# A change to a kernel

A Trainium2 kernel in raw Bass. Each change is traced through the code before it is run; then its result is given, and at the end why.

## The inputs

From the reference program:

~~~python
D_MODEL = 1024
BATCH = 1
SEQ = 256
DEPTH = 1
HEAD_DIM = 64
N_Q_HEADS = D_MODEL // HEAD_DIM
N_KV_HEADS = N_Q_HEADS // 4
Q_PER_KV = N_Q_HEADS // N_KV_HEADS
ATTN_WIDTH = N_Q_HEADS * HEAD_DIM
KV_WIDTH = N_KV_HEADS * HEAD_DIM
WINDOW = 128
ATTN_BLOCK = 128
ROPE_THETA = 10000.0
CONV_WIDTH = D_MODEL
CONV_KERNEL = 3
N_BRANCH = 2
IN_WIDTH = ATTN_WIDTH + 2 * KV_WIDTH + 3 * CONV_WIDTH + N_BRANCH * D_MODEL
N_EXPERTS = 32
TOP_K = 4
D_FF = D_MODEL
SWIGLU_LIMIT = 7.0
SWIGLU_ALPHA = 1.702
MOE_BLOCK = 128
RMS_EPS = 1e-5
kernel_name = "hybrid_swa_shortconv_moe_block"
_drawn_inputs = setup_inputs
def setup_inputs(seed: int = 0) -> dict:
    key = jax.random.key(seed)
    ks = jax.random.split(key, 20)
    f32 = jnp.float32
    nrm = lambda k, shape, s: jax.random.normal(k, shape, f32) * s
    L = DEPTH
    return {
        "x": nrm(ks[0], (BATCH, SEQ, D_MODEL), 1.0),
        "g_mix": 1.0 + nrm(ks[1], (L, D_MODEL), 0.02),
        "w_in": nrm(ks[2], (L, D_MODEL, IN_WIDTH), D_MODEL ** -0.5),
        "b_in": nrm(ks[3], (L, IN_WIDTH), 0.02),
        "sinks": nrm(ks[4], (L, N_Q_HEADS), 0.5),
        "w_conv": nrm(ks[5], (L, CONV_KERNEL, CONV_WIDTH), CONV_KERNEL ** -0.5),
        "w_attn_o": nrm(ks[6], (L, ATTN_WIDTH, D_MODEL), ATTN_WIDTH ** -0.5),
        "w_conv_o": nrm(ks[7], (L, CONV_WIDTH, D_MODEL), CONV_WIDTH ** -0.5),
        "w_out": nrm(ks[8], (L, D_MODEL, D_MODEL), D_MODEL ** -0.5),
        "g_ffn": 1.0 + nrm(ks[9], (L, D_MODEL), 0.02),
        "w_router": nrm(ks[10], (L, D_MODEL, N_EXPERTS), D_MODEL ** -0.5),
        "b_router": nrm(ks[11], (L, N_EXPERTS), 0.01),
        "w_gate": nrm(ks[12], (L, N_EXPERTS, D_MODEL, D_FF), D_MODEL ** -0.5),
        "b_gate": nrm(ks[13], (L, N_EXPERTS, D_FF), 0.02),
        "w_up": nrm(ks[14], (L, N_EXPERTS, D_MODEL, D_FF), D_MODEL ** -0.5),
        "b_up": nrm(ks[15], (L, N_EXPERTS, D_FF), 0.02),
        "w_down": nrm(ks[16], (L, N_EXPERTS, D_FF, D_MODEL), D_FF ** -0.5),
        "b_down": nrm(ks[17], (L, N_EXPERTS, D_MODEL), 0.02),
        "g_final": 1.0 + nrm(ks[18], (D_MODEL,), 0.02),
    }
def setup_inputs(seed=0):
    import zlib
    import numpy as np
    out = dict(_drawn_inputs(seed))
    spreads = {}
    factors = {'sinks': 4.911, 'b_gate': 6.776, 'b_up': 8.0, 'b_down': 6.53, 'g_final': 2.902}
    for name, (base, spread) in spreads.items():
        noise = np.random.default_rng([zlib.crc32(name.encode()), seed]).standard_normal(out[name].shape)
        drawn = base * np.exp(spread * noise) if base else spread * noise
        out[name] = __import__('jax').numpy.asarray(drawn.astype(out[name].dtype))
    for name, factor in factors.items():
        out[name] = (out[name] * factor).astype(out[name].dtype)
    return out
~~~

## The kernel

This version passes the check below. Parts that the changes do not touch are left out, as marked.

~~~python
from contextlib import ExitStack
import concourse.bass as bass
import numpy as np
from concourse import mybir
F32 = mybir.dt.float32
F32R = mybir.dt.float32r
BF16 = mybir.dt.bfloat16
I32 = mybir.dt.int32
U32 = mybir.dt.uint32
ALU = mybir.AluOpType
ACT = mybir.ActivationFunctionType
AX = mybir.AxisListType
P = 128
D = 1024
KB = D // P
T = 256
TT = T // P
HD = 64
NQ = D // HD
NKV = NQ // 4
NE = 32
TOPK = 4
EPS = 1e-5
LIMIT, ALPHA = 7.0, 1.702
CW = 64
CAP = 64
NJ = T * TOPK // CAP - 1
NK = T // CAP - 1
NEVER = 999.0
MASKED = -3.0e38
PW = 256
NIN = 6 * NKV + 2
NP1 = NIN + 12
RING1 = 3
RUN = 4
RUNS = KB // RUN
RING = 32 // RUN
AREAS = RUN // 2
PHYS = [2, 3, 4, 5, 1, 0, 6, 7]
EP = 3 * RUNS
UNROLL = 4
assert EP * UNROLL % RING == 0 and NE % UNROLL == 0
C_ID, C_TRI, C_ONE, C_M0, C_M1 = 0, 128, 256, 384, 512
C_IOTA = 768
C_COS, C_SIN = 832, 1088
C_COL = 1344
C_UP = 1346
C_SEL = 1410
C_W = 1442
def shape_constants():
    c = np.zeros((P, C_W), np.float32)
    p = np.arange(P)
    c[:, C_ID:C_ID + P] = np.eye(P)
    c[:, C_TRI:C_TRI + P] = p[:, None] < p[None, :]
# ... lines 55 to 70 left out
    def __init__(self, eng, sem):
        self.eng, self.sem, self.n, self.base = eng, sem, 0, 0
    def link(self, ins):
        ins.then_inc(self.sem, 1)
        self.n += 1
        self.eng.wait_ge(self.sem, self.base + self.n)
    def begin_loop(self, i, per_turn):
        self.at, self.per_turn, self.before = self.n, per_turn, self.base
        self.base = self.before + i * per_turn
    def end_loop(self, turns):
        assert self.n - self.at == self.per_turn, (self.n - self.at, self.per_turn)
        self.base = self.before
        self.n = self.at + self.per_turn * turns
def hybrid_block(nc, A, out):
    ctx = ExitStack()
    with ctx:
        def sb(name, shape, dt=F32):
            return ctx.enter_context(nc.sbuf_tensor(name, shape, dt))
        def sem(name):
            return ctx.enter_context(nc.semaphore(name))
        ring_at = -(-nc.sbuf_base // 32) * 32
        ring = sb("ring", [P, RING, RUN * D])
        cst = sb("cst", [P, C_W])
        xres = sb("xres", [P, TT, D])
        normed_at = -(-nc.sbuf_base // 32) * 32
        normed = sb("normed", [P, TT, D])
# ... lines 97 to 100 left out
        gbc = sb("gbc", [P, D])
# ... lines 102 to 105 left out
        work = sb("work", [P, 5120])
# ... lines 107 to 111 left out
        small = sb("small", [P, 64])
        G = sb("G", [P, TT, CW], BF16)
# ... lines 114 to 120 left out
        psum = ctx.enter_context(nc.psum_tensor("psum", [P, 8, 512], F32))
        def slot(s):
            return ring[:, s // AREAS, (s % AREAS) * KB * PW:(s % AREAS + 1) * KB * PW]
        def parts(name, at, shape):
            return nc.alloc_sbuf_tensor_at(name, shape, F32R, offset=at)
        def at_slot(s):
            return ring_at + s * KB * PW * 4
# ... lines 128 to 139 left out
        V = ph1[:, 512:1024].rearrange("p (a c) -> p a c", a=TT)
# ... lines 141 to 151 left out
        Gw = work[:, 0:256].rearrange("p (t h c) -> p t h c", t=TT, h=2)
        S = work[:, 256:512]
        xe = work[:, 512:1024].rearrange("p (k c) -> p k c", k=KB)
        gm = work[:, 1024:1536]
        sg = work[:, 1536:2048]
        uc = work[:, 2048:2560]
        act = work[:, 2560:3072]
        act_runs = act.rearrange("p (h i r) -> p h i r", i=P, r=RUN)
        aT = work[:, 3072:3584].rearrange("p (k c) -> p k c", k=KB)
        bdn = normed[0:NE, 0, :]
        bias = work[0:3 * NE, 0:2048].rearrange("p (m n) -> p m n", m=2)
        ysb = work[:, 3584:4096]
        onehot = work[:, 4096:4352].rearrange("p (t k e) -> p t k e", t=TT, k=TOPK)
        lg = work[:, 4352:4416].rearrange("p (t e) -> p t e", t=TT)
        top8 = work[:, 4416:4432].rearrange("p (t k) -> p t k", t=TT)
        topf = work[:, 4432:4448].rearrange("p (t k) -> p t k", t=TT)
        topw = work[:, 4448:4456].rearrange("p (t k) -> p t k", t=TT)
        tops = work[:, 4456:4458]
        topi = sb("topi", [P, TT, 8], U32)
        more = work[:, 4608:4608 + NK * NE]
        bv = ph1[:, 2688:2688 + PW]
        wT = sb("wT", [NE, T])
        Gr = work[:, 4712:4840].rearrange("p (t c) -> p t c", t=TT)
        slot_r = work[:, 4840:4904]
        posT = work[0:NE, 4096:4096 + T]
# ... lines 177 to 182 left out
        ident, tri, ones = cst[:, C_ID:C_ID + P], cst[:, C_TRI:C_TRI + P], cst[:, C_ONE:C_ONE + P]
# ... lines 184 to 188 left out
        weights_used = sem("weights_used")
# ... lines 190 to 193 left out
        ssq_ready, ms_ready, rstd_ready, normed_ready = (sem("ssq_ready"), sem("ms_ready"), sem("rstd_ready"),
                                                         sem("normed_ready"))
# ... lines 196 to 212 left out
                                                                  sem("mid_ready"), sem("low_ready"))
        Gr_ready, slot_r_done, slot_r_ready = sem("Gr_ready"), sem("slot_r_done"), sem("slot_r_ready")
        shifted_ready, topexp_ready, M_ready, ranks_ready = (sem("shifted_ready"), sem("topexp_ready"),
                                                             sem("M_ready"), sem("ranks_ready"))
        nov_ready, wgt_ready, wT_turned, wT_ready = (sem("nov_ready"), sem("wgt_ready"), sem("wT_turned"),
                                                     sem("wT_ready"))
        G_ready, Gw_ready, gathered, xe_ready = sem("G_ready"), sem("Gw_ready"), sem("gathered"), sem("xe_ready")
        gmin_ready, sig_ready, act_ready = sem("gmin_ready"), sem("sig_ready"), sem("act_ready")
        act_turned, aT_ready, S_turned, S_ready, ysb_ready, scattered = (
            sem("act_turned"), sem("aT_ready"), sem("S_turned"), sem("S_ready"), sem("ysb_ready"), sem("scattered"))
        ov_pe, ov_dve = sem("ov_pe"), sem("ov_dve")
        bdn_in = sem("bdn_in")
        gfin_in, x2_ready, out_ready, out_done = sem("gfin_in"), sem("x2_ready"), sem("out_ready"), sem("out_done")
        def pieces(w):
            return w.rearrange("(k p) n -> p k n", p=P)
        w_in, w_ao, w_co, w_o = (pieces(A[n][0]) for n in ("w_in", "w_attn_o", "w_conv_o", "w_out"))
        experts = [A[n].rearrange("l e (p h r) n -> (l e) p h r n", p=P, r=RUN) for n in ("w_up", "w_gate")]
        experts.append(A["w_down"].rearrange("l e (h p r) n -> (l e) p h r n", p=P, r=RUN))
        KCOL, VCOL = D // PW, D // PW + 1
        first = (D + 512) // PW
        CB, CC, CX, GA, GC = (first + 4 * n for n in range(5))
        body_cols = [0, CC, CX, CB, GA, GC]
        def phys(r):
            return PHYS[r]
        block = ctx.enter_context(nc.Block())
        @block.sync
        def _(sp):
            def load1(s, src):
                sp.dma_start(slot(s).rearrange("p (k n) -> p k n", k=KB), src).then_inc(piece_full[s], 16)
            sp.dma_start(xres[:, :, :], A["x"][0].rearrange("(t p) d -> p t d", p=P)).then_inc(x_in, 16)
            load1(0, w_in[:, :, KCOL * PW:(KCOL + 1) * PW])
            load1(1, w_in[:, :, VCOL * PW:(VCOL + 1) * PW])
            load1(2, w_in[:, :, 0:PW])
            def slot_split(n):
                sp.wait_ge(wL0_ready, n + (1 - RING1))
                sp.wait_ge(wL1_ready, n + (1 - RING1))
            ahead = [(0, 1), (0, 2), (0, 3), (0, 4), (0, 5), (1, 0)]
            with sp.Fori(0, NKV - 1) as i:
# ... lines 251 to 257 left out
            for nth, src in enumerate(tail):
                if nth == 7:
                    sp.wait_ge(o_ready, NKV)
                    for m, name in enumerate(("b_up", "b_gate")):
                        for part in range(3):
                            sp.dma_start(bias[part * NE:(part + 1) * NE, m, :], A[name][0]).then_inc(bias_in, 16)
                slot_split(n)
                load1(n % RING1, src)
                n += 1
            def load_expert(e, c, wait):
                for r in range(EP):
                    s = phys((c * EP + r) % RING)
                    wait(r, s)
                    src = experts[r // RUNS][bass.ds(e, 1), :, r % RUNS, :, :]
                    sp.dma_start(ring[:, s, :], src.rearrange("a p r n -> p (a r n)")).then_inc(slot_full[s], 16)
            def expert_turn(it, first):
                for c in range(UNROLL):
                    def wait(r, s):
                        p = c * EP + r
                        if not (first and p < RING):
                            sp.wait_ge(weights_used, it * (UNROLL * EP) + (p + 1 - RING))
                        else:
                            for area in range(s * AREAS, (s + 1) * AREAS):
                                if area < RING1:
                                    slot_split(max(n for n in range(NP1) if n % RING1 == area) + RING1)
                                elif area < 12:
                                    sp.wait_ge(blocks_done, 2 * (NIN + 2 * NKV))
                                    sp.wait_ge(merged_ready, NKV)
                                else:
                                    sp.wait_ge(blocks_done, 2 * NP1)
                    load_expert(it * UNROLL + c, c, wait)
            expert_turn(0, True)
            with sp.Fori(1, NE // UNROLL) as it:
                expert_turn(it, False)
            sp.wait_ge(nov_ready, 1)
            nov = sp.value_load(novt[0:1, 0:1], min_val=0, max_val=NJ)
            with sp.If(nov > 0):
                sp.wait_ge(ov_dve, 3)
                with sp.Fori(0, nov) as j:
                    sp.wait_ge(scattered, j + (NE + 1))
                    e = sp.value_load(eid[0:1, bass.ds(j, 1)], min_val=0, max_val=NE - 1)
                    load_expert(e, 0, lambda r, s: None)
            sp.wait_ge(out_ready, 2)
            sp.dma_start(out[0].rearrange("(t p) d -> p t d", p=P), normed[:, :, :]).then_inc(out_done, 16)
            sp.wait_ge(out_done, 16)
        @block.tensor
        def _(pe):
            def bank(b, lo=0, n=512):
                return psum[:, b, lo:lo + n]
            def project_T(b, n, par, src):
                high, low = src
                for m in range(2):
                    pe.wait_ge((wL0_ready, wL1_ready)[m], n + 1)
                    for k in range(KB):
                        for w, x in ((wH, low), (wH, high), (wL, high)):
                            mm = pe.matmul(bank(b, m * T, T), w[:, par, m, k, :], x[:, k, :],
                                           start=(k == 0 and x is low), stop=(k == KB - 1 and w is wL))
                    mm.then_inc(blocks_done, 1)
            def project(b, n, par, src):
                high, low = src
                pe.wait_ge(wL0_ready, n + 1)
                pe.wait_ge(wL1_ready, n + 1)
                for t in range(TT):
                    for k in range(KB):
                        for x, w in ((low, wH), (high, wH), (high, wL)):
                            mm = pe.matmul(bank(b, t * PW, PW).rearrange("p (m n) -> p m n", m=2),
                                           x[:, k, t * P:(t + 1) * P], w[:, par, :, k, :],
                                           start=(k == 0 and x is low), stop=(k == KB - 1 and w is wL))
                mm.then_inc(blocks_done, 2)
            def turn_normed(done):
                for k in range(KB):
                    for t in range(TT):
                        tr = pe.transpose(bank(3 + k // 2, (k % 2) * T + t * P, P), normed[:, t, k * P:(k + 1) * P], ident)
                    if k % 2:
                        tr.then_inc(done, 1)
            pe.wait_ge(cst_in, 16)
            pe.wait_ge(par_in, 64)
            pe.transpose(bank(7, 0, 92), params[:, :], ident[0:92, 0:92]).then_inc(par_turned, 1)
            pe.wait_ge(normed_ready, 2)
            turn_normed(x_turned)
# ... lines 338 to 341 left out
            with pe.Fori(0, NKV) as i:
# ... lines 343 to 349 left out
                for m in range(2):
                    mm = pe.matmul(psum[:, 4 + m, :].rearrange("p (h s) -> p h s", h=2), q[:, m, P:2 * P],
                                   kz[:, bass.ds(i, 1), :, :].rearrange("p a h s -> p (a h) s"), start=True, stop=True)
                mm.then_inc(scores_ready, 1)
                project_T(1, i * 6 + 4, 0, (hH, hL))
                pe.wait_ge(raw_ready, i + 2)
# ... lines 356 to 392 left out
            def turn_x1(i):
                pe.wait_ge(x1_ready, i + 1)
                if i == 3:
                    pe.wait_ge(xT_ready, 1)
                for k in range(2):
                    for t in range(TT):
                        at = i * PW + k * P
                        tr = pe.transpose(bank(3 + i % 3, k * T + t * P, P), xres[:, t, at:at + P], ident)
                tr.then_inc(x1_turned, 1)
            def route(i):
                pe.wait_ge(xT_ready, i + 1)
                for k in range(2 * i, 2 * i + 2):
                    for t in range(TT):
                        mm = pe.matmul(bank(7 - t, 0, NE), xT[:, k, t * P:(t + 1) * P], wr[:, k, :],
                                       start=(k == 0), stop=(k == KB - 1))
                if i == NKV - 1:
                    mm.then_inc(logits_ready, 1)
# ... lines 410 to 427 left out
            pe.matmul(bank(7, 128, NE), one16, Mb[:, 0, :], start=True, stop=False)
            pe.matmul(bank(7, 128, NE), one16, Mb[:, 1, :], start=False, stop=True).then_inc(ranks_ready, 1)
            def gather(nth):
                pe.wait_ge(G_ready, nth + 1)
                for k in range(KB):
                    for t in range(TT):
                        for part in range(3):
                            mm = pe.matmul(bank(6, k * CW, CW), h2b[:, part, t, k * P:(k + 1) * P], G[:, t, :],
                                           start=(t == 0 and part == 0), stop=(t == TT - 1 and part == 2))
                mm.then_inc(gathered, 1)
            def spread_r(nth, b=7):
                pe.wait_ge(Gr_ready, nth + 1)
                for t in range(TT):
                    mm = pe.matmul(bank(b, 256, CW), ones, Gr[:, t, :], start=(t == 0), stop=(t == TT - 1))
                mm.then_inc(slot_r_done, 1)
            def wide(b, src, c, first_r, uses, bias_of):
                if bias_of is not None:
                    for h in range(2):
                        pe.matmul(psum[64 * h:64 * h + 64, b, :], chosen[:, :], bias3[:, bias_of, h * 512:(h + 1) * 512],
                                  start=True, stop=False, tile_position=(0, 64 * h))
                for r in range(first_r, first_r + RUNS):
                    s = phys((c * EP + r) % RING)
                    pe.wait_ge(slot_full[s], uses(c * EP + r))
                    w = ring[:, s, :].rearrange("p (k n) -> p k n", k=RUN)
                    for k2 in range(RUN):
                        k = RUN * (r % RUNS) + k2
                        for h in range(2):
                            mm = pe.matmul(psum[64 * h:64 * h + 64, b, :], src[:, k, :], w[:, k2, h * 512:(h + 1) * 512],
                                           start=(bias_of is None and k == 0), stop=(k == KB - 1),
                                           tile_position=(0, 64 * h))
                    mm.then_inc(weights_used, 1)
            def scatter(nth, chunk):
                pe.wait_ge(ysb_ready, chunk)
                pe.wait_ge(S_ready, chunk)
                for t in range(TT):
                    for h in range(2):
                        mm = pe.matmul(bank(2 * t + h), S[64 * h:64 * h + 64, t * P:(t + 1) * P],
                                       ysb[64 * h:64 * h + 64, :], start=False, stop=False, skip_group_check=True,
                                       tile_position=(64 * h, 0))
                mm.then_inc(scattered, 1)
            def turn_weights(j):
                pe.wait_ge(Gw_ready, j + 1)
                for t in range(TT):
                    tr = pe.transpose(bank(4, t * P, P), Gw[:, t, :, :].rearrange("p h c -> p (h c)"), ident)
                tr.then_inc(S_turned, 1)
            def turn_act(j):
                pe.wait_ge(act_ready, j + 1)
                for b in range(4):
                    tr = pe.transpose(bank(5, b * P, P), act_runs[:, b // RUN, :, b % RUN], ident)
                tr.then_inc(act_turned, 1)
            def spread_down_bias():
                pe.wait_ge(wgt_ready, 1)
                for t in range(TT):
                    tr = pe.transpose(bank(6, t * P, P)[0:NE], wgt[:, t, 0:NE], ident)
                tr.then_inc(wT_turned, 1)
                pe.wait_ge(wT_ready, 1)
                pe.wait_ge(bdn_in, 16)
                pe.wait_ge(x1_ready, NKV)
                for t in range(TT):
                    for h in range(2):
                        mm = pe.matmul(bank(2 * t + h), wT[:, t * P:(t + 1) * P], bdn[:, h * 512:(h + 1) * 512], start=True,
                                       stop=False, skip_group_check=True)
                mm.then_inc(scattered, 1)
            def expert(j, c, uses):
                pe.wait_ge(xe_ready, j + 1)
                pe.wait_ge(picked, j + 1)
                if j is not first_expert:
                    pe.wait_ge(S_ready, j)
                wide(4, xe, c, 0, uses, 0)
                wide(5, xe, c, RUNS, uses, 1)
                if j is first_expert:
                    spread_down_bias()
                else:
                    scatter(j, j)
                gather(j + 1)
                spread_r(j + 1)
                turn_act(j)
                turn_weights(j)
                pe.wait_ge(aT_ready, j + 1)
                wide(7, aT, c, 2 * RUNS, uses, None)
            pe.wait_ge(low_ready, NKV)
            gather(0)
            pe.wait_ge(bias_rest, 2)
            spread_r(0, 5)
            first_expert = 0
            for c in range(UNROLL):
                expert(c, c, lambda p: 16 * (p // RING + 1))
            first_expert = None
            with pe.Fori(1, NE // UNROLL) as it:
                def uses(p):
                    return it * (16 * UNROLL * EP // RING) + 16 * (p // RING + 1)
                for c in range(UNROLL):
# ... lines 520 to 523 left out
            with pe.If(nov > 0):
# ... lines 525 to 527 left out
                for t in range(TT):
                    mm = pe.matmul(psum[0:NE, 6, 256:257], Mf[:, t, :], cst[:, C_ONE:C_ONE + 1], start=(t == 0),
                                   stop=(t == TT - 1))
                mm.then_inc(ov_pe, 1)
                pe.wait_ge(ov_dve, 1)
                pe.matmul(psum[0:NE, 6, 300:301], tri[0:NE, 0:NE], ovn, start=True, stop=True).then_inc(ov_pe, 1)
                pe.wait_ge(ov_dve, 2)
                pe.matmul(psum[0:1, 6, 320:320 + NJ], cst[0:NE, C_COL:C_COL + 1], ovE, start=True, stop=True)
                for t in range(TT):
                    pe.matmul(bank(6, 352 + t * NJ, NJ), wT[:, t * P:(t + 1) * P], ovE, start=True, stop=True)
                for t in range(TT):
                    pe.matmul(bank(6, 352 + (2 + t) * NJ, NJ), posT[:, t * P:(t + 1) * P], ovE, start=True, stop=False)
                    mm = pe.matmul(bank(6, 352 + (2 + t) * NJ, NJ), ones[0:NE, :], ovK, start=False, stop=True)
                mm.then_inc(ov_pe, 1)
                with pe.Fori(0, nov) as j:
                    def uses(p):
                        return j * 16 + 16 * (NE * EP // RING + 1)
                    gather(j + (NE + 1))
# ... lines 546 to 556 left out
        def _(act_e):
# ... lines 558 to 567 left out
            def square_sums(col):
                for t in range(TT):
                    nc.scalar.activation(normed[:, t, :], xres[:, t, :], ACT.Square,
                                         accum_out=small[:, col + t:col + t + 1]).then_inc(ssq_ready, 1)
            def split_high(n, s, uses, par, fresh=False):
                act_e.wait_ge(piece_full[s], uses)
                for m in range(2):
                    if not fresh:
                        act_e.wait_ge(blocks_done, n * 2 + (m - 3))
                    nc.scalar.copy(wH[:, par, m, :, :],
                                   slot(s).rearrange("p (k n) -> p k n", k=KB)[:, :, m * P:(m + 1) * P],
                                   ).then_inc(wH_ready, 1)
            def split_high_in_turn(i, c):
                split_high(i * 6 + (2 + c), (2 + c) % RING1, i * 32 + 16 * ((2 + c) // RING1 + 1), c % 2)
# ... lines 582 to 660 left out
            def cut_high(i):
                act_e.wait_ge(xg_ready, i + 1)
                at = slice(32 * i, 32 * i + 32)
                nc.scalar.copy(h2k[:, 0, :, at], xg[:, i % 2].rearrange("p t k i -> p (t k) i")).then_inc(high_ready, 1)
            def cut_mid(i):
                act_e.wait_ge(rest_ready, i + 1)
                at = slice(32 * i, 32 * i + 32)
                nc.scalar.copy(h2k[:, 1, :, at], xg[:, i % 2].rearrange("p t k i -> p (t k) i")).then_inc(mid_ready, 1)
            def copy_r(nth, b=7):
                act_e.wait_ge(slot_r_done, nth + 1)
                nc.scalar.copy(slot_r, psum[:, b, 256:256 + CW]).then_inc(slot_r_ready, 1)
            for i in range(NKV):
# ... lines 673 to 676 left out
                for t in range(TT):
                    nc.scalar.activation(squares[TT * i + t], xres[:, t, i * PW:(i + 1) * PW], ACT.Square,
                                         accum_out=small[:, 12 + 4 * t + i:13 + 4 * t + i]).then_inc(ssq_ready, 1)
                cut_high(i)
                if i < NKV - 1:
# ... lines 682 to 685 left out
            act_e.wait_ge(blocks_done, 2 * NP1)
            act_e.dma_start(bdn, A["b_down"][0]).then_inc(bdn_in, 16)
            act_e.dma_start(gbc[:, :], A["g_final"].rearrange("(a d) -> a d", a=1).partition_broadcast(P)).then_inc(gfin_in, 16)
            act_e.wait_ge(shifted_ready, 1)
            nc.scalar.activation(topw, topw, ACT.Exp).then_inc(topexp_ready, 1)
            def take_act(j):
                act_e.wait_ge(act_turned, j + 1)
                nc.scalar.copy(aT.rearrange("p (h b) c -> p b h c", h=2),
                               psum[:, 5, :].rearrange("p (b h c) -> p b h c", b=4, h=2)).then_inc(aT_ready, 1)
            def take_y(used):
                act_e.wait_ge(weights_used, used)
                nc.scalar.copy(ysb, psum[:, 7, :]).then_inc(ysb_ready, 1)
            def squash(j):
                act_e.wait_ge(gmin_ready, j + 1)
                nc.scalar.activation(sg, gm, ACT.Sigmoid, scale=ALPHA).then_inc(sig_ready, 1)
            copy_r(0, 5)
            act_e.wait_ge(wT_turned, 1)
            nc.scalar.copy(wT[:, :], psum[0:NE, 6, 0:256]).then_inc(wT_ready, 1)
            with act_e.Fori(0, NE // UNROLL) as it:
                for c in range(UNROLL):
                    j = it * UNROLL + c
                    squash(j)
                    copy_r(j + 1)
                    take_act(j)
                    take_y(it * (UNROLL * EP) + (c + 1) * EP)
            act_e.wait_ge(nov_ready, 1)
            nov = act_e.value_load(novt[0:1, 0:1], min_val=0, max_val=NJ)
            with act_e.If(nov > 0):
                with act_e.Fori(0, nov) as j:
                    copy_r(j + (NE + 1))
                    squash(j + NE)
                    take_act(j + NE)
                    take_y(j * EP + (NE + 1) * EP)
            act_e.wait_ge(x2_ready, 1)
            square_sums(48)
        @block.vector
        def _(dve):
            v = nc.vector
            steps = Steps(dve, dve_step)
            def ms(col):
                v.tensor_scalar(small[:, col + 2:col + 4], small[:, col:col + 2], 1.0 / D, EPS, ALU.mult,
                                ALU.add).then_inc(ms_ready, 1)
            def rotate(dst):
                for quarter in range(4):
                    a, b = 32 * quarter, 32 * (quarter ^ 1)
                    ins = v.tensor_copy(swp[a:a + 32, :, :], raw[b:b + 32, :, :])
                steps.link(ins)
                cos = cst[:, C_COS:C_COS + T].unsqueeze(1).broadcast_to([P, 2, T])
                sin = cst[:, C_SIN:C_SIN + T].unsqueeze(1).broadcast_to([P, 2, T])
                v.tensor_tensor(dst, raw, cos, ALU.mult)
                steps.link(v.tensor_tensor(swp, swp, sin, ALU.mult))
                v.tensor_tensor(dst, dst, swp, ALU.add).then_inc(rotated, 1)
            def split_low(n, par):
                dve.wait_ge(wH_ready, n * 2 + 2)
                s = (n if isinstance(n, int) else par[0]) % RING1
                p2 = n % 2 if isinstance(n, int) else par[1]
                v.tensor_tensor(wL[:, p2, 1, :, :], slot(s).rearrange("p (k n) -> p k n", k=KB)[:, :, P:2 * P],
                                wH[:, p2, 1, :, :].bitcast(F32), ALU.subtract).then_inc(wL1_ready, 1)
            def split_low_in_turn(i, c):
                split_low(i * 6 + (2 + c), (2 + c, c % 2))
# ... lines 746 to 748 left out
            v.memset(wgt[:, :, NE:NE + 1], 0.0)
            v.tensor_copy(pick[:, :], cst[0:3 * NE, C_SEL:C_SEL + NE]).then_inc(pick_ready, 1)
            steps.link(v.tensor_copy(tri16[:, :], cst[:, C_TRI:C_TRI + 2 * P]))
            dve.wait_ge(ssq_ready, 2)
            ms(0)
            dve.wait_ge(rstd_ready, 1)
            for t in range(TT):
                v.tensor_scalar(normed[:, t, :], xres[:, t, :], small[:, 4 + t:5 + t], None, ALU.mult).then_inc(normed_ready, 1)
            dve.wait_ge(par_turned, 1)
            v.tensor_copy(parT[:, :], psum[:, 7, 0:92]).then_inc(par_ready, 1)
            dve.wait_ge(par_ready, 1)
            for k in range(KB):
                dve.wait_ge(hH_ready, 2 * (k // 2) + 2)
                v.scalar_tensor_tensor(hL[:, k, :], psum[:, 3 + k // 2, (k % 2) * T:(k % 2 + 1) * T], g1T[:, k:k + 1],
                                       hH[:, k, :].bitcast(F32), ALU.mult, ALU.subtract).then_inc(hT_ready, 1)
                if k == 1:
                    split_low(0, None)
# ... lines 766 to 771 left out
            v.tensor_tensor(V, psum[:, 6, :].rearrange("p (t c) -> p t c", t=TT), bv.unsqueeze(1).broadcast_to([P, TT, PW]),
                            ALU.add).then_inc(bank6_read, 1)
            with dve.Fori(0, NKV) as i:
                steps.begin_loop(i, 10)
# ... lines 776 to 850 left out
            def scale_x1(i):
                if i >= 2:
                    dve.wait_ge(low_ready, i - 1)
                dve.wait_ge(x1_ready, i + 1)
                for t in range(TT):
                    at = slice(i * PW, (i + 1) * PW)
                    ins = v.tensor_tensor(xg[:, i % 2, t].rearrange("p k i -> p i k"),
                                          xres[:, t, at].rearrange("p (i k) -> p i k", k=KB),
                                          gbc[:, at].rearrange("p (i k) -> p i k", k=KB), ALU.mult)
                ins.then_inc(xg_ready, 1)
            def rest_of(i):
                dve.wait_ge(high_ready, i + 1)
                dve.wait_ge(xg_ready, i + 1)
                flat = xg[:, i % 2].rearrange("p t k i -> p (t k) i")
                v.tensor_tensor(flat, flat, h2k[:, 0, :, 32 * i:32 * i + 32], ALU.subtract).then_inc(rest_ready, 1)
# ... lines 866 to 907 left out
            steps.link(v.tensor_scalar(pos[:, :, 0:NE], pos[:, :, 0:NE], NEVER, None, ALU.add))
            def one_hot(nth, table, at):
                if not isinstance(nth, int):
                    dve.wait_ge(gathered, nth)
                for t in range(TT):
                    ins = v.tensor_scalar(G[:, t, :], iota, table[:, t, at], None, ALU.is_equal)
                ins.then_inc(G_ready, 1)
                if not isinstance(nth, int):
                    dve.wait_ge(slot_r_done, nth)
                for t in range(TT):
                    ins = v.tensor_scalar(Gr[:, t, :], iota, table[:, t, at], small[:, 10 + t:11 + t], ALU.is_equal, ALU.mult)
                ins.then_inc(Gr_ready, 1)
# ... lines 920 to 930 left out
            ins.then_inc(wgt_ready, 1)
            def one_hot_weights(j, table, weights, at):
                for t in range(TT):
                    ins = v.tensor_scalar(Gw[:, t, :, :], iota.unsqueeze(1).broadcast_to([P, 2, CW]), table[:, t, at],
                                          weights[:, t, at], ALU.is_equal, ALU.mult)
                ins.then_inc(Gw_ready, 1)
            def swiglu(j, used):
                dve.wait_ge(weights_used, used + RUNS)
                v.tensor_scalar(uc, psum[:, 4, :], LIMIT, -LIMIT, ALU.min, ALU.max)
                dve.wait_ge(weights_used, used + 2 * RUNS)
                v.tensor_scalar(gm, psum[:, 5, :], LIMIT, None, ALU.min).then_inc(gmin_ready, 1)
                dve.wait_ge(gmin_ready, j + 1)
                v.scalar_tensor_tensor(uc, uc, 1.0, gm, ALU.add, ALU.mult)
                dve.wait_ge(sig_ready, j + 1)
                steps.link(v.tensor_copy(small[:, 60:61], small[:, 0:1]))
                v.tensor_tensor(act, uc, sg, ALU.mult).then_inc(act_ready, 1)
            def take_weights(j):
                dve.wait_ge(S_turned, j + 1)
                v.tensor_copy(S, psum[:, 4, 0:256]).then_inc(S_ready, 1)
            def take_xe(nth):
                dve.wait_ge(gathered, nth + 1)
                dve.wait_ge(slot_r_ready, nth + 1)
                v.tensor_tensor(xe, psum[:, 6, :].rearrange("p (k c) -> p k c", k=KB),
                                slot_r.unsqueeze(1).broadcast_to([P, KB, CW]), ALU.mult).then_inc(xe_ready, 1)
            take_xe(0)
            steps.link(v.tensor_copy(cnt[:, :], psum[:, 7, 128:128 + NE]))
            for k in range(NK):
                ins = v.tensor_scalar(more[:, k * NE:(k + 1) * NE], cnt[:, :], float((k + 1) * CAP), None, ALU.is_gt)
            steps.link(ins)
            steps.link(v.tensor_reduce(small[:, 54:55], more[:, :], AX.X, ALU.add))
            v.tensor_copy(novt[:, :], small[:, 54:55]).then_inc(nov_ready, 1)
            with dve.Fori(0, NE // UNROLL) as it:
                steps.begin_loop(it, UNROLL)
                for c in range(UNROLL):
                    j = it * UNROLL + c
# ... lines 966 to 972 left out
            with dve.If(nov > 0):
# ... lines 974 to 977 left out
                steps.link(ins)
                v.tensor_reduce(ovn, ovF, AX.X, ALU.add).then_inc(ov_dve, 1)
                dve.wait_ge(ov_pe, 2)
                v.tensor_copy(ovo, psum[0:NE, 6, 300:301])
                v.memset(ovE, 0.0)
                steps.link(v.memset(ovK, 0.0))
                for k in range(NK):
# ... lines 985 to 987 left out
                    steps.link(v.scalar_tensor_tensor(ovK, ovR, float(-CAP * (k + 1)), ovK, ALU.mult, ALU.add))
                v.tensor_copy(small[:, 61:62], small[:, 0:1]).then_inc(ov_dve, 1)
                dve.wait_ge(ov_pe, 3)
                v.tensor_copy(wgtO, psum[:, 6, 352:352 + 2 * NJ].rearrange("p (t j) -> p t j", t=TT))
                v.tensor_copy(posO, psum[:, 6, 352 + 2 * NJ:352 + 4 * NJ].rearrange("p (t j) -> p t j", t=TT))
                v.tensor_copy(eid[:, :], psum[0:1, 6, 320:320 + NJ]).then_inc(ov_dve, 1)
                dve.wait_ge(ov_dve, 3)
                at0 = steps.n
                with dve.Fori(0, nov) as j:
                    steps.begin_loop(j, 1)
                    one_hot(j + (NE + 1), posO, bass.ds(j, 1))
                    one_hot_weights(j + NE, posO, wgtO, bass.ds(j, 1))
                    take_xe(j + (NE + 1))
                    swiglu(j + NE, j * EP + NE * EP)
                    take_weights(j + NE)
                    steps.base = steps.before
            dve.wait_ge(scattered, nov + (NE + 1))
            for t in range(TT):
                ins = v.tensor_tensor(xres[:, t, :], psum[:, 2 * t:2 * t + 2, :].rearrange("p h n -> p (h n)"), xres[:, t, :], ALU.add)
            ins.then_inc(x2_ready, 1)
            dve.wait_ge(ssq_ready, 2 + 2 * NKV + 2)
            ms(48)
            dve.wait_ge(rstd_ready, 3)
            dve.wait_ge(gfin_in, 16)
            for t in range(TT):
                v.scalar_tensor_tensor(normed[:, t, :], xres[:, t, :], small[:, 52 + t:53 + t], gbc[:, :], ALU.mult,
                                       ALU.mult).then_inc(out_ready, 1)
        @block.gpsimd
        def _(pool):
            g = nc.gpsimd
            def rstd(nth, col):
                pool.wait_ge(ms_ready, nth)
                g.tensor_tensor(small[:, col + 4:col + 6], small[:, col + 2:col + 4],
                                cst[:, C_COL + 1:C_COL + 2].broadcast_to([P, 2]), ALU.pow).then_inc(rstd_ready, 1)
            g.memset(kz, 0.0).then_inc(kz_ready, 1)
            pool.wait_ge(cst_in, 16)
            rstd(1, 0)
            def split_low(n, s, par):
                pool.wait_ge(wH_ready, n * 2 + 1)
                g.tensor_tensor(wL[:, par, 0, :, :], slot(s).rearrange("p (k n) -> p k n", k=KB)[:, :, 0:P],
                                wH[:, par, 0, :, :].bitcast(F32), ALU.subtract).then_inc(wL0_ready, 1)
            for n in range(3):
                split_low(n, n, n % 2)
            with pool.Fori(0, NKV) as i:
                for c in range(1, 7):
                    split_low(i * 6 + (2 + c), (2 + c) % RING1, c % 2)
                    if c == 2:
                        pool.wait_ge(bank6_read, i + 1)
                        g.tensor_copy(vcur, V[:, :, bass.ds(i * HD, HD)]).then_inc(vcur_ready, 1)
                    if c == 5:
                        pool.wait_ge(zH_ready, i + 1)
                        g.tensor_tensor(zL[:, bass.ds(i * 2, 2), :], ycv, zH[:, bass.ds(i * 2, 2), :].bitcast(F32),
                                        ALU.subtract).then_inc(zL_ready, 1)
            def low_of(i):
                pool.wait_ge(mid_ready, i + 1)
                at = slice(32 * i, 32 * i + 32)
                g.tensor_tensor(h2k[:, 2, :, at], xg[:, i % 2].rearrange("p t k i -> p (t k) i"), h2k[:, 1, :, at],
                                ALU.subtract).then_inc(low_ready, 1)
            for n in range(NIN + 1, NP1):
                split_low(n, n % RING1, n % 2)
                if n > NIN + 2 * NKV + 1:
                    low_of(n - NIN - 2 * NKV - 2)
                if n == NIN + 4:
                    pool.wait_ge(bias_cut, 1)
                    g.tensor_tensor(bias[0:2 * NE], bias[0:2 * NE], bias3[0:2 * NE, :, :], ALU.subtract).then_inc(bias_rest, 1)
                if n == NIN + 9:
                    pool.wait_ge(bias_cut, 2)
                    pool.wait_ge(bias_rest, 1)
                    g.tensor_tensor(bias3[0:NE, :, :], bias[0:NE], bias3[0:NE, :, :], ALU.subtract).then_inc(bias_rest, 1)
            low_of(NKV - 2)
            rstd(2, 6)
            low_of(NKV - 1)
            def choose(e, nth):
                pool.wait_ge(gathered, nth)
                g.tensor_copy(chosen[:, :], pick[:, bass.ds(e, 1)].broadcast_to([3 * NE, CW])).then_inc(picked, 1)
            pool.wait_ge(pick_ready, 1)
            with pool.Fori(0, NE) as j:
                choose(j, j + 1)
            pool.wait_ge(nov_ready, 1)
            nov = pool.value_load(novt[0:1, 0:1], min_val=0, max_val=NJ)
            with pool.If(nov > 0):
                pool.wait_ge(ov_dve, 3)
                with pool.Fori(0, nov) as j:
                    e = pool.value_load(eid[0:1, bass.ds(j, 1)], min_val=0, max_val=NE - 1)
                    choose(e, j + (NE + 2))
            rstd(3, 48)
_INS = ["x", "g_mix", "w_in", "b_in", "sinks", "w_conv", "w_attn_o", "w_conv_o", "w_out", "g_ffn", "w_router", "b_router",
        "w_gate", "b_gate", "w_up", "b_up", "w_down", "b_down", "g_final"]
def kernel(**inputs):
    import concourse.bacc as _bacc
    from concourse.bass_utils import run_bass_kernel_spmd as _run
    nc = _bacc.Bacc("TRN2", target_bir_lowering=False, num_devices=1)
    arrays, args = {}, {}
    given = {name: np.ascontiguousarray(inputs[name]) for name in _INS}
    given["constants"] = shape_constants()
    for name, a in given.items():
        arrays[f"in_{name}"] = a
        args[name] = nc.dram_tensor(f"in_{name}", a.shape, mybir.dt.from_np(a.dtype), kind="ExternalInput").ap()
    out = nc.dram_tensor("out_0", (1, T, D), F32, kind="ExternalOutput").ap()
    hybrid_block(nc, args, out)
    r = _run(nc, [arrays], core_ids=[0])
    return r.results[0]["out_0"]
~~~

## The check

Each version is built for the chip and then run in the instruction-level simulator with its race detector on. The run must end, and the outputs must be finite and agree with the reference within bounds. A version can fail by a data race, a semaphore race, a deadlock, NaN or inf, wrong values, a read of memory that it has not written, or a refusal by the build. The simulator fills memory that was never written with NaN and refuses most reads of bytes that still belong to an earlier tile.

## Change 1, to the kernel above

~~~diff
--- before.py
+++ after.py
@@ -39,6 +39,8 @@
 PHYS = [2, 3, 4, 5, 1, 0, 6, 7]
 EP = 3 * RUNS
 UNROLL = 4
+SSQ0 = 2 + 2 * NKV
+RSTD0 = 2
 assert EP * UNROLL % RING == 0 and NE % UNROLL == 0
 C_ID, C_TRI, C_ONE, C_M0, C_M1 = 0, 128, 256, 384, 512
 C_IOTA = 768
@@ -161,6 +163,7 @@
         bdn = normed[0:NE, 0, :]
         bias = work[0:3 * NE, 0:2048].rearrange("p (m n) -> p m n", m=2)
         ysb = work[:, 3584:4096]
+        ysq = work[:, 0:2048].rearrange("p (b n) -> p b n", b=2 * TT)
         onehot = work[:, 4096:4352].rearrange("p (t k e) -> p t k e", t=TT, k=TOPK)
         lg = work[:, 4352:4416].rearrange("p (t e) -> p t e", t=TT)
         top8 = work[:, 4416:4432].rearrange("p (t k) -> p t k", t=TT)
@@ -222,7 +225,8 @@
             sem("act_turned"), sem("aT_ready"), sem("S_turned"), sem("S_ready"), sem("ysb_ready"), sem("scattered"))
         ov_pe, ov_dve = sem("ov_pe"), sem("ov_dve")
         bdn_in = sem("bdn_in")
-        gfin_in, x2_ready, out_ready, out_done = sem("gfin_in"), sem("x2_ready"), sem("out_ready"), sem("out_done")
+        gfin_in, x2g_ready, out_done = sem("gfin_in"), sem("x2g_ready"), sem("out_done")
+        out_ready = [sem(f"out_ready{t}") for t in range(TT)]
         def pieces(w):
             return w.rearrange("(k p) n -> p k n", p=P)
         w_in, w_ao, w_co, w_o = (pieces(A[n][0]) for n in ("w_in", "w_attn_o", "w_conv_o", "w_out"))
@@ -294,12 +298,13 @@
             with sp.If(nov > 0):
                 sp.wait_ge(ov_dve, 3)
                 with sp.Fori(0, nov) as j:
-                    sp.wait_ge(scattered, j + (NE + 1))
+                    sp.wait_ge(ysb_ready, j + NE)
                     e = sp.value_load(eid[0:1, bass.ds(j, 1)], min_val=0, max_val=NE - 1)
                     load_expert(e, 0, lambda r, s: None)
-            sp.wait_ge(out_ready, 2)
-            sp.dma_start(out[0].rearrange("(t p) d -> p t d", p=P), normed[:, :, :]).then_inc(out_done, 16)
-            sp.wait_ge(out_done, 16)
+            for t in range(TT):
+                sp.wait_ge(out_ready[t], 1)
+                sp.dma_start(out[0, t * P:(t + 1) * P, :], normed[:, t, :]).then_inc(out_done, 16)
+            sp.wait_ge(out_done, 16 * TT)
         @block.tensor
         def _(pe):
             def bank(b, lo=0, n=512):
@@ -461,10 +466,9 @@
                 pe.wait_ge(S_ready, chunk)
                 for t in range(TT):
                     for h in range(2):
-                        mm = pe.matmul(bank(2 * t + h), S[64 * h:64 * h + 64, t * P:(t + 1) * P],
-                                       ysb[64 * h:64 * h + 64, :], start=False, stop=False, skip_group_check=True,
-                                       tile_position=(64 * h, 0))
-                mm.then_inc(scattered, 1)
+                        pe.matmul(bank(2 * t + h), S[64 * h:64 * h + 64, t * P:(t + 1) * P],
+                                  ysb[64 * h:64 * h + 64, :], start=False, stop=False, skip_group_check=True,
+                                  tile_position=(64 * h, 0)).then_inc(scattered, 1)
             def turn_weights(j):
                 pe.wait_ge(Gw_ready, j + 1)
                 for t in range(TT):
@@ -485,22 +489,25 @@
                 pe.wait_ge(x1_ready, NKV)
                 for t in range(TT):
                     for h in range(2):
-                        mm = pe.matmul(bank(2 * t + h), wT[:, t * P:(t + 1) * P], bdn[:, h * 512:(h + 1) * 512], start=True,
-                                       stop=False, skip_group_check=True)
-                mm.then_inc(scattered, 1)
+                        pe.matmul(bank(2 * t + h), ident, xres[:, t, h * 512:(h + 1) * 512], start=True, stop=False,
+                                  skip_group_check=True)
+                        pe.matmul(bank(2 * t + h), wT[:, t * P:(t + 1) * P], bdn[:, h * 512:(h + 1) * 512], start=False,
+                                  stop=False, skip_group_check=True).then_inc(scattered, 1)
             def expert(j, c, uses):
                 pe.wait_ge(xe_ready, j + 1)
                 pe.wait_ge(picked, j + 1)
                 if j is not first_expert:
                     pe.wait_ge(S_ready, j)
                 wide(4, xe, c, 0, uses, 0)
-                wide(5, xe, c, RUNS, uses, 1)
                 if j is first_expert:
                     spread_down_bias()
                 else:
-                    scatter(j, j)
+                    pe.wait_ge(ysb_ready, j)
                 gather(j + 1)
                 spread_r(j + 1)
+                wide(5, xe, c, RUNS, uses, 1)
+                if j is not first_expert:
+                    scatter(j, j)
                 turn_act(j)
                 turn_weights(j)
                 pe.wait_ge(aT_ready, j + 1)
@@ -704,10 +711,11 @@
             with act_e.Fori(0, NE // UNROLL) as it:
                 for c in range(UNROLL):
                     j = it * UNROLL + c
+                    copy_r(j + 1)
                     squash(j)
-                    copy_r(j + 1)
                     take_act(j)
                     take_y(it * (UNROLL * EP) + (c + 1) * EP)
+            act_e.wait_ge(ysb_ready, NE)
             act_e.wait_ge(nov_ready, 1)
             nov = act_e.value_load(novt[0:1, 0:1], min_val=0, max_val=NJ)
             with act_e.If(nov > 0):
@@ -716,8 +724,13 @@
                     squash(j + NE)
                     take_act(j + NE)
                     take_y(j * EP + (NE + 1) * EP)
-            act_e.wait_ge(x2_ready, 1)
-            square_sums(48)
+            for b in range(2 * TT):
+                act_e.wait_ge(scattered, nov * 4 + (4 * NE + b + 1))
+                nc.scalar.activation(ysq[:, b, :], psum[:, b, :], ACT.Square, scale=D ** -0.5,
+                                     accum_out=small[:, 44 + b:45 + b]).then_inc(ssq_ready, 1)
+            act_e.wait_ge(rstd_ready, RSTD0 + 1)
+            act_e.wait_ge(x2g_ready, 2)
+            nc.scalar.activation(normed[:, 0, :], normed[:, 0, :], ACT.Copy, scale=small[:, 52:53]).then_inc(out_ready[0], 1)
         @block.vector
         def _(dve):
             v = nc.vector
@@ -947,9 +960,10 @@
             def take_weights(j):
                 dve.wait_ge(S_turned, j + 1)
                 v.tensor_copy(S, psum[:, 4, 0:256]).then_inc(S_ready, 1)
-            def take_xe(nth):
-                dve.wait_ge(gathered, nth + 1)
+            def take_xe(nth, used=None):
                 dve.wait_ge(slot_r_ready, nth + 1)
+                if used is not None:
+                    dve.wait_ge(weights_used, used)
                 v.tensor_tensor(xe, psum[:, 6, :].rearrange("p (k c) -> p k c", k=KB),
                                 slot_r.unsqueeze(1).broadcast_to([P, KB, CW]), ALU.mult).then_inc(xe_ready, 1)
             take_xe(0)
@@ -1001,17 +1015,24 @@
                     swiglu(j + NE, j * EP + NE * EP)
                     take_weights(j + NE)
                     steps.base = steps.before
-            dve.wait_ge(scattered, nov + (NE + 1))
-            for t in range(TT):
-                ins = v.tensor_tensor(xres[:, t, :], psum[:, 2 * t:2 * t + 2, :].rearrange("p h n -> p (h n)"), xres[:, t, :], ALU.add)
-            ins.then_inc(x2_ready, 1)
-            dve.wait_ge(ssq_ready, 2 + 2 * NKV + 2)
-            ms(48)
-            dve.wait_ge(rstd_ready, 3)
             dve.wait_ge(gfin_in, 16)
-            for t in range(TT):
-                v.scalar_tensor_tensor(normed[:, t, :], xres[:, t, :], small[:, 52 + t:53 + t], gbc[:, :], ALU.mult,
-                                       ALU.mult).then_inc(out_ready, 1)
+            def times_gain(b):
+                dve.wait_ge(ssq_ready, SSQ0 + b + 1)
+                t, at = b // 2, slice((b % 2) * 512, (b % 2 + 1) * 512)
+                v.tensor_tensor(normed[:, t, at], psum[:, b, :], gbc[:, at], ALU.mult).then_inc(x2g_ready, 1)
+            def mean_square(t):
+                dve.wait_ge(ssq_ready, SSQ0 + 2 * t + 2)
+                v.tensor_scalar(small[:, 48 + t:49 + t], small[:, 44 + 2 * t:45 + 2 * t], small[:, 45 + 2 * t:46 + 2 * t], EPS,
+                                ALU.add, ALU.add).then_inc(ms_ready, 1)
+            times_gain(0)
+            mean_square(0)
+            times_gain(1)
+            times_gain(2)
+            mean_square(1)
+            times_gain(3)
+            dve.wait_ge(rstd_ready, RSTD0 + 2)
+            dve.wait_ge(x2g_ready, 4)
+            v.tensor_scalar(normed[:, 1, :], normed[:, 1, :], small[:, 53:54], None, ALU.mult).then_inc(out_ready[1], 1)
         @block.gpsimd
         def _(pool):
             g = nc.gpsimd
@@ -1058,19 +1079,24 @@
             rstd(2, 6)
             low_of(NKV - 1)
             def choose(e, nth):
-                pool.wait_ge(gathered, nth)
+                if nth is not None:
+                    pool.wait_ge(act_turned, nth)
                 g.tensor_copy(chosen[:, :], pick[:, bass.ds(e, 1)].broadcast_to([3 * NE, CW])).then_inc(picked, 1)
             pool.wait_ge(pick_ready, 1)
-            with pool.Fori(0, NE) as j:
-                choose(j, j + 1)
+            choose(0, None)
+            with pool.Fori(1, NE) as j:
+                choose(j, j)
             pool.wait_ge(nov_ready, 1)
             nov = pool.value_load(novt[0:1, 0:1], min_val=0, max_val=NJ)
             with pool.If(nov > 0):
                 pool.wait_ge(ov_dve, 3)
                 with pool.Fori(0, nov) as j:
                     e = pool.value_load(eid[0:1, bass.ds(j, 1)], min_val=0, max_val=NE - 1)
-                    choose(e, j + (NE + 2))
-            rstd(3, 48)
+                    choose(e, j + NE)
+            for t in range(TT):
+                pool.wait_ge(ms_ready, RSTD0 + t + 1)
+                g.tensor_tensor(small[:, 52 + t:53 + t], small[:, 48 + t:49 + t], cst[:, C_COL + 1:C_COL + 2],
+                                ALU.pow).then_inc(rstd_ready, 1)
 _INS = ["x", "g_mix", "w_in", "b_in", "sinks", "w_conv", "w_attn_o", "w_conv_o", "w_out", "g_ffn", "w_router", "b_router",
         "w_gate", "b_gate", "w_up", "b_up", "w_down", "b_down", "g_final"]
 def kernel(**inputs):
~~~

### Trace

1. The diff, hunk by hunk.
- Constants `SSQ0 = 10` and `RSTD0 = 2`.
- `ysq` is a new view of `work[:, 0:2048]`, four blocks of 512 columns.
- `x2_ready` and `out_ready` become `x2g_ready` and a list of two `out_ready` semaphores.
- SP: the overflow load waits on `ysb_ready`; the store is split per t.
- PE `scatter` and `spread_down_bias`: four increments of `scattered` each, one per bank 0..3; the residual enters through `ident`.
- PE `expert`: gather and spread_r move before `wide(5)`, scatter moves after it.
- ACT: `copy_r` before `squash`; new `ysb_ready` wait; squares read from PSUM banks 0..3 into `ysq`, with sums in `small` 44..47.
- DVE: `take_xe` drops its `gathered` wait and gains `used`; new tail with `times_gain` and `mean_square`.
- Pool: `choose` waits on `act_turned`; rstd per t.

2. Count of `scattered`. `spread_down_bias` gives 4. Experts 1..31 give 4 each. The scatter after the loop stands in left-out lines; the old wait `nov + (NE + 1)` means NE + nov scatters plus the bias group. The new total is 4(NE + 1 + nov). With nov = 0 that is 132, and 128 stand before the last scatter. ACT waits for 129, 130, 131 and 132 for b = 0..3. Each last-scatter matmul writes bank 2t+h alone, so increment b+1 marks bank b finished. Matmuls complete in program order per the Trainium skill's TensorE page, across tiles too. The bank contents are therefore ordered for the reader.

3. Does the write of `ysq` have the same cover? ACT, b = 0: `act_e.wait_ge(scattered, nov * 4 + (4 * NE + b + 1))`, then Square writes `ysq[:, 0, :]`, which is `work[:, 0:512]` on all 128 partitions. The same columns carry `Gw = work[:, 0:256]` and `S = work[:, 256:512]`. `S` is the stationary operand of the scatter: `S[64 * h:64 * h + 64, t * P:(t + 1) * P]`.
The last scatter by hand:
- matmul 1 (t=0, h=0) reads S partitions 0..63, work columns 256..383, increments to 129;
- matmul 2 (t=0, h=1) reads partitions 64..127, columns 256..383, to 130;
- matmul 3 (t=1, h=0) reads partitions 0..63, columns 384..511, to 131;
- matmul 4 (t=1, h=1) reads partitions 64..127, columns 384..511, to 132.

ACT is released at 129. Matmuls 2, 3 and 4 still have reads of `S` that no wait covers, and the b = 0 activation writes all of columns 256..511.

4. Could another wait close it? ACT's earlier waits are `ysb_ready` NE, `nov_ready`, and in the overflow branch those of `copy_r`, `squash`, `take_act` and `take_y`. All concern work before the last scatter, which itself waits for `ysb_ready`. In the old code DVE waited for the whole scatter and ACT then wrote squares into `normed`, away from `S`. Here nothing orders matmuls 2..4 before the write. The other blocks: b = 1 covers `xe`, b = 2 covers `gm` and `sg`, b = 3 starts at column 1536 and covers `sg`; their readers are past. `ysb` at 3584 is outside. `b = 0` collides, and on every schedule the pair is unordered.

5. Moved `gather(j + 1)` and xe. `take_xe(j + 1)` writes `xe` while `wide(5)` of expert j reads it. The main DVE loop is left out, and unchanged, so it passes no `used`. Before the change ACT ran `squash(j)` before `copy_r(j + 1)`, and squash needs `gmin_ready` from `swiglu(j)`; take_xe(j+1) ahead of that gmin would have deadlocked the passing version. So it follows `dve.wait_ge(weights_used, used + 2 * RUNS)`, which covers `wide(5)`. The dropped `gathered` wait is covered because spread_r follows gather on PE and matmuls complete in order.

6. Deadlock through the new order? PE wants `G_ready` j+2 before `wide(5)`, while swiglu waits for `wide(5)`. That is safe if `one_hot(j + 1)` precedes `swiglu(j)` in the DVE loop. Those lines are left out; the overflow loop shows one_hot first. Not guessed at further. `copy_r(j + 1)` ahead of squash needs only spread_r(j+1), which does not depend on that squash. It overwrites `slot_r` after xe_ready j+1, which PE awaited at the top of the expert.

7. Bank 7. `spread_r(j + 1)` writes columns 256..319 after `pe.wait_ge(ysb_ready, j)`, so take_y(j-1) has finished reading. `wide(7)` comes after `aT_ready`, and ACT's copy_r precedes take_act. Ordered. Bank 6 is free once xe_ready reaches j+1.

8. `choose(j, j)` waits for act_turned j, raised by `turn_act(j - 1)`, after both bias matmuls of expert j-1. `chosen` is free; `picked` still reaches j+1. The overflow's j + NE matches, given its left-out PE lines turn act once per trip.

9. SP overflow: ysb_ready j + NE follows take_y of expert NE+j-1, which waited for all its weights, so ring slots are free.

10. Tail. ssq before it is 2 + 8 = 10 = SSQ0. DVE reads bank b only after ACT's square of b, so the same bank never has two readers at once. Sums 44..47 go to 48, 49, then 52, 53 through `ms_ready` 3, 4 and `rstd_ready` 3, 4. EPS is added once and scale D^-0.5 squared gives 1/D. ACT's final Copy waits for x2g 2 and rstd 3, DVE's for 4 and 4. SP waits for each half. PSUM input to `tensor_tensor` is a single one. Legal.

11. Residual: `ident` times xres with start=True, then the bias matmul with start=False in the same bank, after `x1_ready` NKV. Values hold.

12. Weighing. The certain fault is the overlap of `ysq[:, 0, :]` with `S` under a wait that covers one of four scatter matmuls. It may also spoil values, since ACT can overwrite `S` before later matmuls load it, but the race is met with it. The DVE loop order in step 6 stays a small possibility of a hang. The forecast is a data race between ACT's first square and the last scatter's reads.

Verdict before the run: it fails with a data race (chance of passing: 6 in 100).

### Result

The version failed with a data race.

~~~text
RaceCondition: Single-core race (core 0)
WRITE(work) without proper synchronization with prior op READ(work) which is PE instruction #5608, but this WRITE is only synchronized with PE instructions through #5607.
Prior Instruction I-2750 :  PE Matmult out=[dt.float32@psum_set+512:[[4096, 128], [1, 512]]] in=[dt.float32@work_set+331264:[[5120, 64], [1, 512]], dt.float32@work_set+327936:[[5120, 64], [1, 128]]] start_tensor_calc=False stop_tensor_calc=False tile_size=(64, 128) tile_position=(64, 0)  update:S[scattered]++1
Current Instruction I-3415 : ACT Activation wait:S[scattered]>=R[Activation_tmp_3412] out=[dt.float32@work_set:[[5120, 128], [1, 512]], dt.float32@small_set+44:[[64, 128], [1, 1]]] in=[dt.float32@psum_set:[[4096, 128], [1, 512]], 0, 0.03125, 0] func=ActivationFunctionType.Square  update:S[ssq_ready]++1
~~~

## Trying a fix

Step 3 found it: #5608, writing `psum_set+512`, is its matmul 2, whose operands 3328 columns apart are `ysb` and `S` column 256; `scattered` at 129 covers #5607 only. `ysq` must leave `S`; columns 1024..3071 also avoid `xe`, whose last writer's place is left out.

~~~diff
--- before.py
+++ after.py
@@ -164,5 +164,5 @@
         bias = work[0:3 * NE, 0:2048].rearrange("p (m n) -> p m n", m=2)
         ysb = work[:, 3584:4096]
-        ysq = work[:, 0:2048].rearrange("p (b n) -> p b n", b=2 * TT)
+        ysq = work[:, 1024:3072].rearrange("p (b n) -> p b n", b=2 * TT)
         onehot = work[:, 4096:4352].rearrange("p (t k e) -> p t k e", t=TT, k=TOPK)
         lg = work[:, 4352:4416].rearrange("p (t e) -> p t e", t=TT)
~~~

The four squares now land on `gm`, `sg`, `uc` and `act`. Their last readers precede `act_ready` or are the transposes that raise `act_turned`, which ACT awaited in `take_act`. `S` and `ysb` stay intact, the four per-bank waits remain, and no count or space total changes. The tail's `small` columns and semaphores have not yet been run, and left-out views could share these columns, so a hidden second fault is possible but unlikely. Chance of passing: 88 in 100.

The patched version passed the check.

The failing run named only the overlap of block b = 0 with `S`. The patch moves all four blocks, so the pass does not show whether another block would have raced at its old place. The pass also covers the rest of the tail, of which the failing run reported only the first square; the patched version was not run on a chip. It cures the fault: ACT no longer writes the scatter's operands. No wait was added, and the four early per-bank reads stay. Avoiding `xe` was a precaution over a left-out loop; no run shows that block 1 would have raced there.

## Why change 1 failed

A wait covers the instruction whose increment meets it and those ordered before it, not the later matmuls of the same scatter. That rule comes from the code and the check. Before the change one increment closed the whole scatter, and ACT wrote its squares into `normed`. The Trainium skill's architecture page calls unsynchronised access between engines a real hazard, so a chip is exposed too; whether `S` would be overwritten before it is loaded was not run.

The trace in hindsight. The real cause was reached. Step 3 decided it, with the exact matmul that the message names.

A false statement: step 4 says "b = 2 covers `gm` and `sg`". Block b = 2 is columns 1024..1535, `gm` alone; `sg` is block b = 3, columns 1536..2047. Step 4 also weighs only the readers of `xe` for b = 1. `take_xe` writes `xe` as well, and its last call in the main loop is left out. Its finding that the collision is with b = 0 agrees with the race reported.

The total of 132 in step 2 and the sum slots in step 10 recount correctly.

Steps 5 and 6 lean on the left-out main DVE loop, and steps 2 and 8 on left-out PE lines. The patched version differs only in `ysq` and passes, so it has no hang of the kind that step 6 left open. The overflow path in steps 8 and 9 is settled only if the check's inputs take it, which is not shown.

To carry over. When one completion count is split into an increment per matmul so that a reader can start early, check what the released instruction writes against the operands of the matmuls still to come, as well as the bank that it reads.
